# A change to a kernel

A Trainium2 kernel in Tile. Each change is traced through the code before it is run; then its result is given, and at the end why.

## The inputs

From the reference program:

~~~python
D_MODEL = 1024
BATCH = 1
SEQ = 512
DEPTH = 1
DEC_BATCH = 8
DEC_SEQ = 8
PAST_LEN = 2048
PAGE_SIZE = 128
N_HEADS = 8
N_KV_HEADS = 2
HEAD_DIM = 64
Q_GROUP = N_HEADS // N_KV_HEADS
WINDOW = 128
ATT_WIDTH = N_HEADS * HEAD_DIM
KV_WIDTH = N_KV_HEADS * HEAD_DIM
CHUNK = 128
SGU_WIDTH = D_MODEL // 2
SGU_GROUPS = 4
SGU_GROUP_DIM = SGU_WIDTH // SGU_GROUPS
N_BRANCH = 2
SPLITS = (ATT_WIDTH,
          ATT_WIDTH + KV_WIDTH,
          ATT_WIDTH + 2 * KV_WIDTH,
          ATT_WIDTH + 2 * KV_WIDTH + SGU_WIDTH,
          ATT_WIDTH + 2 * KV_WIDTH + 2 * SGU_WIDTH,
          ATT_WIDTH + 2 * KV_WIDTH + 2 * SGU_WIDTH + D_MODEL)
IN_WIDTH = ATT_WIDTH + 2 * KV_WIDTH + 2 * SGU_WIDTH + N_BRANCH * D_MODEL
PEER_HEADS = 8
PEER_N_KEYS = 128
PEER_N_EXPERTS = PEER_N_KEYS * PEER_N_KEYS
PEER_TOPK = 16
PEER_QDIM = 256
PEER_HALF = PEER_QDIM // 2
PEER_BLOCK = 256
PLE_DIM = 256
EPS = 1e-6
NEG_INF = -1e30
kernel_name = "hybrid_swa_sgu_peer_decoder_step"
~~~

The reference program's inputs, by name, type and shape:

~~~text
x_prompt: float32 [1, 512, 1024]
x_sample: float32 [8, 8, 1024]
cache_k: float32 [1, 8, 128, 2, 64]
cache_v: float32 [1, 8, 128, 2, 64]
p_prompt: float32 [1, 1, 512, 256]
p_sample: float32 [1, 8, 8, 256]
attn_norm_g: float32 [1, 1024]
w_in: float32 [1, 1024, 3840]
q_norm_g: float32 [1, 64]
k_norm_g: float32 [1, 64]
attn_sinks: float32 [1, 8]
sgu_norm_g: float32 [1, 512]
sgu_norm_b: float32 [1, 512]
sgu_w: float32 [1, 4, 128, 128]
sgu_b: float32 [1, 4, 128]
w_branch_a: float32 [1, 512, 1024]
w_branch_b: float32 [1, 512, 1024]
w_out: float32 [1, 1024, 1024]
ffn_norm_g: float32 [1, 1024]
peer_w_q: float32 [1, 1024, 2048]
peer_sub_keys: float32 [1, 8, 2, 128, 128]
peer_u: float32 [1, 16384, 1024]
peer_v: float32 [1, 16384, 1024]
ple_norm_g: float32 [1, 1024]
w_ple: float32 [1, 256, 1024]
w_ple_gate: float32 [1, 1024, 1024]
~~~

## The kernel

This version passes the check below.

~~~python
from contextlib import ExitStack
import concourse.bass as bass
import concourse.tile as tile
from concourse import mybir
from concourse._compat import with_exitstack
F32 = mybir.dt.float32
F32R = mybir.dt.float32r
BF16 = mybir.dt.bfloat16
U32 = mybir.dt.uint32
AF = mybir.ActivationFunctionType
ALU = mybir.AluOpType
AX = mybir.AxisListType
PSUM = bass.MemoryType.PSUM
DRAM = bass.MemoryType.DRAM
P = 128
D = 1024
NT = 576
NB = 384
KC = 8
NS = 64
NJ = 128
TB = 16
JB = 8
GP = [0.5, 0.0, 1.65]
G2 = (1.6, 2.0)
SPILL = set(range(2, 40, 2))
NSP = len(SPILL)
GT = (2.0, 3.5)
ONE = (1, 2)
TAIL0 = 112
TAIL1 = 122
S1_TOPK = (4, 9, 14)
TBK = 7
S1_END = 6
RING = 44
NXP = 24
S1_PRE = 33
TILES = [(512, 64), (0, 128), (128, 128), (256, 128), (384, 128)]
HALVES = (slice(0, 256), slice(256, 576))
EPS = 1e-6
STARTS = [0, 16, 24, 29, 33, 36, 38, 40, 42, 43, 44, 45, 46, 47, 48, 49]
@with_exitstack
def tile_decoder_step(ctx: ExitStack, tc: tile.TileContext, a, o):
    nc = tc.nc
    V, A, T, G, S = nc.vector, nc.scalar, nc.tensor, nc.gpsimd, nc.sync
    def pool(stack, name, bufs, side="left", **kw):
        return stack.enter_context(tc.tile_pool(name=name, bufs=bufs, side=side, reuse_waits="tile", **kw))
    const = pool(ctx, "const", 1)
    wp = pool(ctx, "wp", 2)
    dr = ctx.enter_context(tc.tile_pool(name="dr", bufs=1, space=DRAM))
    psM = ctx.enter_context(tc.tile_pool(name="psM", bufs=2, space=PSUM))
    def cload(name, shape, pl=None):
        t = (pl or const).tile(shape, F32, name="c_" + name, bufs=1)
        S.dma_start(t, a[name])
        return t
    def split(src, hi, lo):
        A.activation(hi, src, AF.Copy)
        V.tensor_sub(lo, src, hi.bitcast(F32))
    def load_block(src, shape=(P, KC, P)):
        raw = wp.tile(list(shape), F32, name="w_raw", bufs=4)
        S.dma_start(raw, src)
        hi = wp.tile(list(shape), F32R, name="w_hi", bufs=3)
        lo = wp.tile(list(shape), F32R, name="w_lo", bufs=3)
        with tc.high_priority(offset=1000):
            split(raw, hi, lo)
        return hi, lo
    def tform(ps, w, x, wk=0, nk=KC):
        n, i = 3 * nk, 0
        for k in range(nk):
            for wi, xi in ((0, 0), (0, 1), (1, 0)):
                mark_pe[0] = T.matmul(ps, lhsT=w[wi][:, wk + k, :], rhs=x[xi][k], start=i == 0,
                                   stop=i == n - 1)
                i += 1
    mark_pe = [None]
    def after(ins, earlier):
        tc.add_manual_dep(ins.ins, earlier.ins.name, mybir.DependencyInfo(
            mybir.DependencyClass.NoSync, mybir.DependencyReason.DATA), reason="pace")
    def mm():
        return psM.tile([P, 512], F32, name="mm")
    eps = const.tile([P, 3], F32, name="eps")
    V.memset(eps[:, 0:1], EPS)
    V.memset(eps[:, 1:2], 64.0 * EPS)
    ones = const.tile([P, P], F32, name="ones")
    V.memset(ones, 1.0)
    x1d = dr.tile([KC, P, NB], F32, name="x1d")
    pld = dr.tile([NT, D], F32, name="pld")
    ad = dr.tile([NSP, P, NB], F32, name="ad")
    gd = dr.tile([NJ // JB, P, NB // TB, JB, TB], F32, name="gd")
    psBs = ExitStack()
    psB = psBs.enter_context(tc.tile_pool(name="psB", bufs=2, space=PSUM))
    c4s, e1s, e2s = ExitStack(), ExitStack(), ExitStack()
    xp = pool(ctx, "xp", 4, "right")
    c4 = pool(c4s, "c4", 7, "right")
    e1 = pool(e1s, "e1", 2, "right")
    e2 = pool(e2s, "e2", 2, "right")
    def f4(dt=F32):
        return c4.tile([P, 4, NT], dt, name="c4")
    def x4():
        return xp.tile([P, 4, NT], F32R, name="x4")
    def f8(mk, *args):
        t = [mk(*args), mk(*args)]
        return [t[k // 4][:, k % 4, :] for k in range(KC)]
    def tt():
        return e1.tile([P, NT], F32, name="t", bufs=3)
    def bank(tag):
        return psB.tile([P, 512], F32, name=tag)
    def joint(w, x, out, wk=0, nk=KC, bk=mm):
        for cols in HALVES:
            ps = bk()[:, :cols.stop - cols.start]
            tform(ps, w, [[xi[k][:, cols] for k in range(nk)] for xi in x], wk, nk)
            out(ps, cols)
    def sumsq():
        tot = e1.tile([P, NT], F32, name="rstd", bufs=1)
        def add(k, x):
            sq = tt() if k else tot
            A.activation(sq, x, AF.Square)
            if k:
                V.tensor_tensor(tot, tot, sq, op=ALU.add)
            if k == KC - 1:
                A.activation(eps[:, 2:3], sq[:, 0:1], AF.Sqrt)
        return tot, add
    def rstd_cols(tot, rs):
        ps = bank("sc")
        for c0, r in TILES:
            for p0 in range(0, P, r):
                T.matmul(ps[p0:p0 + r, c0 // P:c0 // P + 1], lhsT=tot[:, c0:c0 + r], rhs=ones[:, 0:1],
                         start=True, stop=True)
        A.activation(rs, ps[:, 0:5], AF.Sqrt, scale=1.0 / D, bias=eps[:, 0:1])
        V.reciprocal(rs, rs)
    def rstd_rows(tot, bk):
        rs = e1.tile([P, 5], F32, name="rs", bufs=1)
        rstd_cols(tot, rs)
        for cols in HALVES:
            rstd = bk()[:, :cols.stop - cols.start]
            for c in range(cols.start, cols.stop, P):
                r = min(P, NT - c)
                dg = e1.tile([P, P], F32, name="pw", bufs=3)
                A.activation(dg[:r, :r], ident[:r, :r], AF.Copy, scale=rs[:r, c // P:c // P + 1])
                T.matmul(rstd[:, c - cols.start:c - cols.start + r], lhsT=ones[:r, :], rhs=dg[:r, :r],
                         start=True, stop=True)
            yield cols, rstd
    vecs = cload("vecs", [P, 18])
    xT = f8(f4)
    for k in range(KC):
        S.dma_start(xT[k], a["xT"][k])
        if k == 1:
            first = load_block(a["w_in"][0])
    ident = cload("ident", [P, P])
    xn = (f8(x4), f8(x4))
    tot, add = sumsq()
    for k in range(KC):
        with tc.high_priority(offset=500):
            add(k, xT[k])
        A.activation(xn[0][k], xT[k], AF.Copy, scale=vecs[:, k:k + 1])
        V.scalar_tensor_tensor(xn[1][k], xT[k], vecs[:, k:k + 1], xn[0][k].bitcast(F32),
                               op0=ALU.mult, op1=ALU.subtract)
    rn = e1.tile([P, NT], F32, name="rn", bufs=1)
    with tc.high_priority(offset=500):
        for cols, ps in rstd_rows(tot, lambda: bank("sc")):
            A.activation(rn[:, cols], ps, AF.Copy)
    def w_chunk(c, dst, out):
        def scaled(ps, cols):
            with tc.high_priority(offset=1000):
                V.tensor_tensor(dst[:, cols], ps, rn[:, cols], op=ALU.mult)
            out(cols)
        joint(load_block(a["w_in"][c]) if c else first, xn, scaled)
    kraw, vTr = tt(), tt()
    w_chunk(0, kraw, lambda cols: None)
    bo = cload("blockones", [P, P], e2)
    bo2 = cload("bo2", [P, 2])
    ident2 = cload("ident2", [P, NS])
    sinkp = cload("sink_p", [P, 8])
    sinks = cload("sink_s", [P, 4])
    trilT = cload("trilT", [P, P], e2)
    maskS = cload("maskS", [NS, NS], e2)
    tabs = cload("tabs", [P, 48])
    iota = cload("iota", [P, P])
    cst = const.tile([P, 3, 16], BF16, name="cst")
    V.tensor_copy(cst.rearrange("p a b -> p (a b)"), tabs)
    ksq = tt()
    A.activation(ksq, kraw, AF.Square)
    w_chunk(1, vTr, lambda cols: None)
    kT = e2.tile([P, NT], F32, name="kT", bufs=1)
    rk = e1.tile([P, NT], F32, name="rstd", bufs=1)
    for cols in HALVES:
        pk = bank("pv")[:, :cols.stop - cols.start]
        T.matmul(pk, lhsT=bo, rhs=ksq[:, cols], start=True, stop=True)
        A.activation(rk[:, cols], pk, AF.Sqrt, scale=1.0 / 64, bias=eps[:, 0:1])
        V.reciprocal(rk[:, cols], rk[:, cols])
    V.scalar_tensor_tensor(kT, kraw, vecs[:, 17:18], rk, op0=ALU.mult, op1=ALU.mult)
    S.dma_start(o["k"], kT[:, 384:])
    qT = f4()
    rq = e2.tile([P, 4, 4, 2], F32, name="rq", bufs=1)
    rqs = e2.tile([P, 2, 2], F32, name="rqs", bufs=1)
    qs = e2.tile([P, 2, 4, 4, 8], F32, name="qs", bufs=1)
    qsq = e2.tile([P, 2, 4, 4, 8], F32, name="qsq", bufs=1)
    vt = e2.tile([P, 5, P], F32, name="vt", bufs=1)
    pq = bank("sc")
    prev = []
    def q_sums(g, sq):
        for b in range(4):
            c0 = (b * 4 + g) * 2
            T.matmul(pq[:, c0:c0 + 2], lhsT=sq[:, b * P:(b + 1) * P], rhs=bo2, start=True, stop=True)
        A.activation(qsq[:, :, :, g, :], sq[:, 512:].rearrange("p (u b t) -> p u b t", u=2, b=4), AF.Copy)
        A.activation(qs[:, :, :, g, :], qT[:, g, 512:].rearrange("p (u b t) -> p u b t", u=2, b=4), AF.Copy)
    for g in range(4):
        sq = tt()
        def q_out(cols):
            A.activation(qT[:, g, cols], sq[:, cols], AF.Copy, scale=vecs[:, 16:17])
            A.activation(sq[:, cols], sq[:, cols], AF.Square)
        w_chunk(2 + g, sq, q_out)
        if g == 0:
            pv = bank("pt")
            for t in range(4):
                T.transpose(out=pv[:, t * P:(t + 1) * P], in_=vTr[:, t * P:(t + 1) * P], identity=ident)
            A.activation(vt[:, 0:4, :], pv.rearrange("p (t c) -> p t c", t=4), AF.Copy)
            pv = bank("pt")
            T.transpose(out=pv[:NS, 0:P], in_=vTr[:, 512:], identity=ident)
            A.activation(vt[:NS, 4, :], pv[:NS, 0:P], AF.Copy)
            S.dma_start(o["v"][0:P], vt[:, 3, :])
            S.dma_start(o["v"][P:], vt[:NS, 4, :])
        else:
            q_sums(*prev)
        prev = (g, sq)
    biasp = e2.tile([P, 8, 256], BF16, name="b8", bufs=1)
    V.tensor_copy(biasp[:, 0, 0:1], kT[:, 0:1])
    G.dma_start(biasp, a["bias_p"])
    biass = e2.tile([P, 4, 192], BF16, name="b4", bufs=1)
    V.tensor_copy(biass[:, 0, 0:1], kT[:, 0:1])
    G.dma_start(biass, a["bias_s"])
    ckT = e2.tile([P, 8, P], F32, name="ld4")
    S.dma_start(ckT, a["cache_kT"])
    cv = e2.tile([P, 8, P], F32, name="ld4")
    S.dma_start(cv, a["cache_v"])
    def softmax(s, nk, sink):
        mx = e2.tile([P, 4], F32, name="mx")
        V.tensor_reduce(mx, s[:, :, :nk], axis=AX.X, op=ALU.max)
        V.tensor_tensor(mx, mx, sink, op=ALU.max)
        es = e2.tile([P, 4], F32, name="es")
        V.tensor_sub(es, sink, mx)
        nm = e2.tile([P, 4], F32, name="nm")
        V.tensor_scalar(nm, mx, -1.0, None, op0=ALU.mult)
        A.activation(es, es, AF.Exp)
        sm = e2.tile([P, 4], F32, name="sm")
        for i in range(4):
            A.activation(s[:, i, :nk], s[:, i, :nk], AF.Exp, bias=nm[:, i:i + 1],
                         accum_out=sm[:, i:i + 1])
        V.tensor_tensor(sm, sm, es, op=ALU.add)
        V.reciprocal(sm, sm)
        for i in range(4):
            V.tensor_scalar(s[:, i, :nk], s[:, i, :nk], sm[:, i:i + 1], None, op0=ALU.mult)
    def scores_p(b, kv):
        nk = 256 if b else P
        kc0 = (b - 1) * P if b else 0
        pr = slice(kv * 64, kv * 64 + 64)
        s = e2.tile([P, 4, 256], F32, name="s", bufs=3)
        for gg in range(2):
            sps = bank("sc").rearrange("p (b c) -> p b c", b=2)
            for g in (2 * gg, 2 * gg + 1):
                T.matmul(sps[:, g % 2, :nk], lhsT=qT[pr, g, b * P:(b + 1) * P], rhs=kT[pr, kc0:kc0 + nk],
                         start=True, stop=True)
            for g in (2 * gg, 2 * gg + 1):
                V.scalar_tensor_tensor(s[:, g, :nk], sps[:, g % 2, :nk], rq[:, b, g, kv:kv + 1],
                                       biasp[:, kv * 4 + g, 256 - nk:], op0=ALU.mult, op1=ALU.add)
        softmax(s, nk, sinkp[:, kv * 4:kv * 4 + 4])
        return s
    def values_p(b, kv, s, pvs):
        nk = 256 if b else P
        t0 = b - 1 if b else 0
        pr = slice(kv * 64, kv * 64 + 64)
        for j in range(nk // P):
            pt = bank("pt")
            for g in range(4):
                T.transpose(out=pt[:, g * P:(g + 1) * P], in_=s[:, g, j * P:(j + 1) * P], identity=ident)
            pT = e2.tile([P, 512], F32, name="pT")
            A.activation(pT, pt, AF.Copy)
            T.matmul(pvs[pr, :], lhsT=vt[:, t0 + j, pr], rhs=pT, start=j == 0, stop=j == nk // P - 1)
        if kv:
            A.activation(qT[:, :, b * P:(b + 1) * P], pvs.rearrange("p (g t) -> p g t", g=4), AF.Copy)
    def scores_s():
        s = e2.tile([P, 4, 256], F32, name="s", bufs=3)
        for kv in range(2):
            pr = slice(kv * 64, kv * 64 + 64)
            sps = bank("sc").rearrange("p (b c) -> p b c", b=2)
            for u in range(2):
                i = kv * 2 + u
                for b in range(4):
                    T.matmul(sps[b * 32:(b + 1) * 32, u, :P],
                             lhsT=qs[pr, u, b].rearrange("p g t -> p (g t)"), rhs=ckT[pr, u * 4 + b, :],
                             start=True, stop=True)
                T.matmul(sps[:, u, P:192], lhsT=qs[pr, u].rearrange("p b g t -> p (b g t)"),
                         rhs=kT[pr, 512:], start=True, stop=True)
                V.scalar_tensor_tensor(s[:, i, :192], sps[:, u, :192], rqs[:, u, kv:kv + 1], biass[:, i, :],
                                       op0=ALU.mult, op1=ALU.add)
        softmax(s, 192, sinks)
        return s
    def values_s(s):
        pT = e2.tile([P, 512], F32, name="pT")
        pt = bank("pt")
        for i in range(4):
            T.transpose(out=pt[:, i * P:(i + 1) * P], in_=s[:, i, :P], identity=ident)
        A.activation(pT, pt, AF.Copy)
        pTn = e2.tile([P, 512], F32, name="pT")
        pt = bank("pt")
        for i in range(4):
            T.transpose(out=pt[:NS, i * P:(i + 1) * P], in_=s[:, i, P:192], identity=ident)
        A.activation(pTn[:NS], pt[:NS], AF.Copy)
        pvs = bank("pv")
        for kv in range(2):
            pr = slice(kv * 64, kv * 64 + 64)
            for u in range(2):
                i = kv * 2 + u
                T.matmul(pvs[pr, u * P:(u + 1) * P], lhsT=vt[:NS, 4, pr], rhs=pTn[:NS, i * P:(i + 1) * P],
                         start=True, stop=False)
                for b in range(4):
                    T.matmul(pvs[pr, u * P + b * 32:u * P + (b + 1) * 32], lhsT=cv[:, u * 4 + b, pr],
                             rhs=pT[:, i * P + b * 32:i * P + (b + 1) * 32], start=False, stop=b == 3)
        for u in range(2):
            pview = pvs[:, u * P:(u + 1) * P].rearrange("p (b g t) -> p g b t", b=4, g=4)
            cols = slice(512 + u * 32, 512 + (u + 1) * 32)
            A.activation(qT[:, :, cols].rearrange("p g (b t) -> p g b t", b=4), pview, AF.Copy)
    def attention():
        q_sums(*prev)
        A.activation(rq.rearrange("p n g k -> p (n g k)"), pq[:, :32], AF.Sqrt, bias=eps[:, 1:2])
        V.reciprocal(rq, rq)
        for u in range(2):
            T.matmul(pq[:, 32 + 2 * u:34 + 2 * u], lhsT=qsq[:, u].rearrange("p b g t -> p (b g t)"),
                     rhs=bo2, start=True, stop=True)
        A.activation(rqs.rearrange("p u k -> p (u k)"), pq[:, 32:36], AF.Sqrt, bias=eps[:, 1:2])
        V.reciprocal(rqs, rqs)
        yield
        s = scores_s()
        yield
        nxt = scores_p(0, 0)
        values_s(s)
        items = [(b, kv) for b in range(4) for kv in range(2)]
        for i, (b, kv) in enumerate(items):
            yield
            s = nxt
            if i + 1 < len(items):
                nxt = scores_p(*items[i + 1])
            if kv == 0:
                pvs = bank("pv")
            values_p(b, kv, s, pvs)
    def sgu():
        lng = e2.tile([P, 1024], F32, name="ld4")
        S.dma_start(lng, a["sgu_gb"])
        sgb = e2.tile([P, 4, 192], F32, name="sgb", bufs=1)
        S.dma_start(sgb, a["sgu_b"])
        wmT = e2.tile([P, 4, P], F32, name="wmT", bufs=1)
        S.dma_start(wmT, a["sgu_wT"])
        V.tensor_tensor(wmT, wmT, trilT[:, None, :].to_broadcast([P, 4, P]), op=ALU.mult)
        wmS = e2.tile([NS, 4, NS], F32, name="wmS", bufs=1)
        S.dma_start(wmS, a["sgu_wS"])
        V.tensor_tensor(wmS, wmS, maskS[:, None, :].to_broadcast([NS, 4, NS]), op=ALU.mult)
        for b in range(5):
            yield
            samp = b == 4
            r = NS if samp else P
            cols = slice(b * P, b * P + r)
            pt = bank("pt")
            for g in range(4):
                T.transpose(out=pt[:r, g * P:(g + 1) * P], in_=svT[:, g, cols], identity=ident)
            st = e2.tile([P, 6], F32, name="bst")
            V.bn_stats(st[:r], pt[:r])
            mv = e2.tile([P, 2], F32, name="bmv")
            V.bn_aggr(mv[:r], st[:r])
            rs = e2.tile([P, 1], F32, name="brs")
            A.activation(rs[:r], mv[:r, 1:2], AF.Sqrt, bias=eps[:r, 0:1])
            V.reciprocal(rs[:r], rs[:r])
            vn = e2.tile([P, 512], F32, name="vn", bufs=1)
            V.tensor_scalar(vn[:r], pt[:r], mv[:r, 0:1], rs[:r], op0=ALU.subtract, op1=ALU.mult)
            V.tensor_tensor(vn[:r], vn[:r], lng[:r, 0:512], op=ALU.mult)
            V.tensor_tensor(vn[:r], vn[:r], lng[:r, 512:], op=ALU.add)
            if samp:
                S.dma_start(o["vn"][P:], vn[:NS])
            elif b == 3:
                S.dma_start(o["vn"][0:P], vn)
            yield
            pm = bank("sc")
            pmv = pm[:, :4 * r].rearrange("p (g t) -> p g t", g=4)
            for g in range(4):
                T.matmul(pmv[:, g, :], lhsT=vn[:r, g * P:(g + 1) * P],
                         rhs=wmS[:, g, :] if samp else wmT[:, g, :], start=True, stop=True)
            m = e2.tile([P, 4, P], F32, name="m", bufs=1)
            V.tensor_tensor(m[:, :, :r], pmv, sgb[:, :, P:] if samp else sgb[:, :, 0:P], op=ALU.add)
            V.tensor_tensor(suT[:, :, cols], m[:, :, :r], suT[:, :, cols], op=ALU.mult)
    def side():
        yield from attention()
        yield from sgu()
    def ple(tiles):
        wl_ = [load_block(a["w_ple"][k], (P, D)) for k in range(2)]
        for c0, r in tiles:
            pt = e1.tile([P, 2, P], F32, name="pw", bufs=3)
            S.dma_start(pt[:, :, :r], a["pT"][:, :, c0:c0 + r])
            ph, pl = (e1.tile([P, 2, P], F32R, name="pw", bufs=3) for _ in range(2))
            split(pt[:, :, :r], ph[:, :, :r], pl[:, :, :r])
            for hh in range(2):
                ps = bank("pv")
                i = 0
                for k in range(2):
                    for xi, wi in ((ph, 0), (ph, 1), (pl, 0)):
                        T.matmul(ps[:r], lhsT=xi[:, k, :r], rhs=wl_[k][wi][:, hh * 512:(hh + 1) * 512],
                                 start=i == 0, stop=i == 5)
                        i += 1
                st = e1.tile([P, 512], F32, name="st")
                A.activation(st[:r], ps[:r], AF.Copy)
                S.dma_start(pld[c0:c0 + r, hh * 512:(hh + 1) * 512], st[:r])
    svT, suT = f4(), f4()
    sg4 = []
    sgs = []
    work = side()
    for i in range(24):
        if i < 8:
            t, g = (svT, suT)[i // 4], i % 4
            z = t[:, g, :]
            w_chunk(6 + i, z, lambda cols: A.activation(z[:, cols], z[:, cols], AF.Gelu_apprx_tanh))
        else:
            c, br = divmod(i - 8, 2)
            if (i - 8) % 4 == 0:
                sg4.append(f4())
            sg = sg4[-1][:, (i - 8) % 4, :]
            w_chunk(14 + 8 * br + c, sg, lambda cols: A.activation(sg[:, cols], sg[:, cols], AF.Sigmoid))
            sgs.append(sg)
        next(work, None)
    for _ in work:
        pass
    ah, al, mh, ml = x4(), x4(), x4(), x4()
    for g in range(4):
        split(qT[:, g, :], ah[:, g, :], al[:, g, :])
    for g in range(4):
        split(suT[:, g, :], mh[:, g, :], ml[:, g, :])
    e2s.close()
    ple(TILES[:3])
    ahl = [[t[:, g, :] for g in range(4)] for t in (ah, al)]
    mhl = [[t[:, g, :] for g in range(4)] for t in (mh, ml)]
    hs = ([], [])
    for c in range(KC):
        w = load_block(a["w_br"][c])
        for i, (x, k0_) in enumerate(((ahl, 0), (mhl, 4))):
            sg = sgs[2 * c + i]
            joint(w, x, lambda ps, cols: V.tensor_tensor(sg[:, cols], sg[:, cols], ps, op=ALU.mult), k0_, 4,
                  (mm, lambda: bank("sc"))[i])
        ga = tt()
        V.tensor_tensor(ga, sgs[2 * c], sgs[2 * c + 1], op=ALU.add)
        if c % 4 == 0:
            h4 = [f4(F32R), f4(F32R)]
        for h, t in zip(hs, h4):
            h.append(t[:, c % 4, :])
        split(ga, hs[0][c], hs[1][c])
    gp = pool(ctx, "gp", 2)
    rows = ExitStack()
    rowp = pool(rows, "rowp", 5)
    def row(shape=(P, D), dt=F32):
        return rowp.tile(list(shape), dt, name="row")
    x1 = f8(f4)
    xg = (f8(x4), f8(x4))
    tot, add = sumsq()
    for c in range(KC):
        w = load_block(a["w_out"][c])
        xc = tt()
        S.dma_start(xc, a["xT"][c])
        joint(w, hs, lambda ps, cols: V.tensor_tensor(x1[c][:, cols], ps, xc[:, cols], op=ALU.add))
        S.dma_start(x1d[c], x1[c][:, P:512])
        gcol = vecs[:, 8 + c:9 + c]
        A.activation(xg[0][c], x1[c], AF.Copy, scale=gcol)
        V.scalar_tensor_tensor(xg[1][c], x1[c], gcol, xg[0][c].bitcast(F32), op0=ALU.mult, op1=ALU.subtract)
        if c:
            add(c - 1, x1[c - 1])
    add(KC - 1, x1[KC - 1])
    ple(TILES[3:])
    tilesA = TILES[:2]
    accs, xrs, ixs, gts = [], [], [], []
    rs2 = const.tile([P, 5], F32, name="rs2")
    rstd_cols(tot, rs2)
    grow = row()
    S.dma_start(grow, a["ffn_g"])
    for c0, r in tilesA:
        acc_t = gp.tile([P, D], F32, name="acc")
        xr_t = gp.tile([P, D], F32, name="xr")
        if r == NS:
            V.memset(acc_t[NS:], 0.0)
        for hh in range(2):
            hs = slice(hh * 512, (hh + 1) * 512)
            pt = bank("pt")
            for k in range(4):
                x1k = x1[hh * 4 + k][:, c0:c0 + r]
                T.transpose(out=pt[:r, k * P:(k + 1) * P], in_=x1k, identity=ident)
                if r == NS:
                    T.matmul(pt[NS:, k * P:(k + 1) * P], lhsT=x1k, rhs=ident, start=True, stop=True)
            A.activation(acc_t[:r, hs], pt[:r], AF.Copy)
            V.scalar_tensor_tensor(xr_t[:, hs], pt, rs2[:, c0 // P:c0 // P + 1], grow[:, hs],
                                   op0=ALU.mult, op1=ALU.mult)
        accs.append(acc_t)
        xrs.append(xr_t)
    e1s.close()
    c4s.close()
    xds = ExitStack()
    xdp = pool(xds, "xd", 2, "right")
    xn2 = [xdp.tile([P, KC, NB], F32R, name="xd") for _ in range(2)]
    tqs = ExitStack()
    tq = pool(tqs, "tq", 2)
    tks = ExitStack()
    tk = pool(tks, "tk", 1, "right")
    rn2 = tq.tile([P, NB], F32, name="rn2", bufs=1)
    def norm_row():
        ps = bank("pt")[:, :NB]
        for b in range(3):
            dg = tq.tile([P, P], F32, name="dg")
            A.activation(dg, ident, AF.Copy, scale=rs2[:, b + 1:b + 2])
            T.matmul(ps[:, b * P:(b + 1) * P], lhsT=ones, rhs=dg, start=True, stop=True)
        A.activation(rn2, ps, AF.Copy)
    def norm_x(k):
        xc = tq.tile([P, NB], F32, name="xc")
        S.dma_start(xc, x1d[k])
        V.scalar_tensor_tensor(xc, xc, vecs[:, 8 + k:9 + k], rn2, op0=ALU.mult, op1=ALU.mult)
        split(xc, xn2[0][:, k, :], xn2[1][:, k, :])
    TOPK = ((4, 4), (0, 8), (1, 8), (2, 8), (3, 8))
    top = [tk.tile([P, 2, 8, 16], F32, name="top", bufs=5) for _ in TOPK]
    tix = [tk.tile([P, 2, 8, 16], U32, name="tix", bufs=5) for _ in TOPK]
    scs = [None]
    def key_scores(h, c, qp, sk):
        ps = bank("sc")
        sc = tq.tile([P, 4, P], F32, name="sc")
        for b in range(4):
            T.matmul(ps[:, b * P:(b + 1) * P], lhsT=qp[:, b * P:(b + 1) * P], rhs=sk, start=True, stop=True)
        if h < 4:
            scs[0] = bank("pv")[:, 0:P]
        T.matmul(scs[0][h // 4 * NS:(h // 4 + 1) * NS], lhsT=qp[:, 512:], rhs=sk, start=True, stop=True)
        A.activation(sc, ps.rearrange("p (t n) -> p t n", t=4), AF.Copy)
        todo = [(ti, h, sc[:, b, :]) for ti, (b, _) in enumerate(TOPK) if b < 4]
        if h >= 4:
            ss_ = tq.tile([P, P], F32, name="scs")
            A.activation(ss_, scs[0], AF.Copy)
            todo.insert(0, (0, h - 4, ss_))
        for ti, h_, src in todo:
            m8, i8 = top[ti][:, c, h_, :], tix[ti][:, c, h_, :]
            sc2 = tq.tile([P, P], F32, name="sc2")
            V.max(m8[:, 0:8], src)
            V.match_replace(out=sc2, in_to_replace=m8[:, 0:8], in_values=src, imm_value=-3e38)
            V.max(m8[:, 8:16], sc2)
            V.max_index(i8[:, 0:8], m8[:, 0:8], src)
            V.max_index(i8[:, 8:16], m8[:, 8:16], sc2)
    def retrieve(ti, idx_out):
        nh = TOPK[ti][1]
        n = nh * 16
        s0, s1 = top[ti][:, 0, :nh], top[ti][:, 1, :nh]
        def new(name, shape, dt=BF16, pl=tk, **kw):
            t = pl.tile([P, 8] + list(shape), dt, name=name, **kw)
            return t[:, :nh]
        cand = new("cand", [50], F32, bufs=1)
        for ai, nb in ((0, 16), (1, 8), (2, 5), (3, 4), (4, 3)):
            st = STARTS[ai]
            V.tensor_tensor(cand[:, :, st:st + nb], s0[:, :, ai:ai + 1].to_broadcast([P, nh, nb]),
                            s1[:, :, 0:nb], op=ALU.add)
        V.tensor_tensor(cand[:, :, 36:42].rearrange("p h (x y) -> p h x y", x=3),
                        s0[:, :, 5:8][:, :, :, None].to_broadcast([P, nh, 3, 2]),
                        s1[:, :, 0:2][:, :, None, :].to_broadcast([P, nh, 3, 2]), op=ALU.add)
        V.tensor_tensor(cand[:, :, 42:50], s0[:, :, 8:16], s1[:, :, 0:1].to_broadcast([P, nh, 8]), op=ALU.add)
        yield
        best = new("best", [16], F32)
        pos = new("pos", [16], U32)
        for h in range(nh):
            if h == 4:
                yield
            c2 = tk.tile([P, 50], F32, name="c2")
            V.max(best[:, h, 0:8], cand[:, h, :])
            V.match_replace(out=c2, in_to_replace=best[:, h, 0:8], in_values=cand[:, h, :], imm_value=-3e38)
            V.max(best[:, h, 8:16], c2)
            V.max_index(pos[:, h, 0:8], best[:, h, 0:8], cand[:, h, :])
            V.max_index(pos[:, h, 8:16], best[:, h, 8:16], c2)
        def spread(src):
            sp = new("sp", [16, 16], bufs=1)
            A.activation(sp.rearrange("p h k a -> p (h k) a"),
                         src.rearrange("p h k -> p (h k)")[:, :, None].to_broadcast([P, n, 16]), AF.Copy)
            return sp
        def tab(i):
            return cst[:, i, :][:, None, :].to_broadcast([P, n, 16])
        def flat(t):
            return t.rearrange("p h k a -> p (h k) a")
        def lookup(name, ge, in1, is_flat, levels):
            t = new("pr", [16, 16], bufs=1)
            if is_flat:
                V.tensor_tensor(flat(t), flat(ge), in1, op=ALU.mult)
            else:
                V.tensor_tensor(t, ge, in1, op=ALU.mult)
            e = new(name, [16], F32, bufs=2).rearrange("p h k -> p (h k)")
            w = 16
            for _ in range(levels):
                w //= 2
                u = new("l%d" % w, [16, w], bufs=1)
                V.tensor_tensor(flat(u), flat(t)[:, :, 0:w], flat(t)[:, :, w:2 * w], op=ALU.add)
                t = u
            if w > 2:
                V.tensor_reduce(e, flat(t), axis=AX.X, op=ALU.add)
            else:
                V.tensor_tensor(e, flat(t)[:, :, 0], flat(t)[:, :, 1], op=ALU.add)
            return e
        yield
        posp = spread(pos)
        ib = tk.tile([P, 2, 8, 16], BF16, name="ib")
        A.activation(ib[:, :, :nh], tix[ti][:, :, :nh], AF.Copy)
        d0 = new("d0", [16])
        A.activation(d0[:, :, 0:1], ib[:, 0, :nh, 0:1], AF.Copy)
        V.tensor_tensor(d0[:, :, 1:16], ib[:, 0, :nh, 1:16], ib[:, 0, :nh, 0:15], op=ALU.subtract)
        ge = new("ge", [16, 16], bufs=1)
        V.tensor_tensor(flat(ge), flat(posp), tab(0), op=ALU.is_ge)
        stv = lookup("stv", ge, tab(1), True, 3)
        yield
        bb = new("bb", [16])
        V.tensor_tensor(bb.rearrange("p h k -> p (h k)"), pos.rearrange("p h k -> p (h k)"), stv, op=ALU.subtract)
        bbp = spread(bb)
        e0 = lookup("e0", ge, d0[:, :, None, :].to_broadcast([P, nh, 16, 16]), False, 1)
        gt = new("gate", [16], F32, gp if idx_out else tk, bufs=2)
        V.tensor_tensor(gt, best, best[:, :, 0:1].to_broadcast([P, nh, 16]), op=ALU.subtract)
        b_ = TOPK[ti][0]
        A.activation(gt, gt, AF.Exp, scale=rs2[:, b_:b_ + 1])
        den = tk.tile([P, 8], F32, name="den")[:, :nh]
        V.tensor_reduce(den, gt, axis=AX.X, op=ALU.add)
        V.reciprocal(den, den)
        V.tensor_tensor(gt, gt, den[:, :, None].to_broadcast([P, nh, 16]), op=ALU.mult)
        yield
        eq = new("ge", [16, 16], bufs=1)
        V.tensor_tensor(flat(eq), flat(bbp), tab(2), op=ALU.is_equal)
        e1 = lookup("e1", eq, ib[:, 1, :nh][:, :, None, :].to_broadcast([P, nh, 16, 16]), False, 3)
        gtf = gt.rearrange("p h k -> p (h k)")
        if not idx_out:
            found[ti] = e0, e1, gtf
            return
        idx = gp.tile([P, P], U32, name="idx")
        V.scalar_tensor_tensor(idx[:, :n], e1, 128.0, e0, op0=ALU.mult, op1=ALU.add)
        ixs.append(idx)
        gts.append(gtf)
    steps, mark, done = [], [None], [0]
    def gather(n, after):
        mark[0] = after
        for _ in range(n if steps else 0):
            next(steps[0], None)
            done[0] += 1
    def gather_row(table, ix):
        row_ = row()
        ins = G.indirect_dma_start(out=row_, out_offset=None, in_=table,
                                   in_offset=bass.IndirectOffsetOnAxis(ap=ix, axis=0))
        if mark[0] is not None:
            after(ins, mark[0])
        return row_
    def gather_steps():
        for ti, ns in ((0, NS), (1, P)):
            dots = gp.tile([P, P], F32, name="dots")
            wts = gp.tile([P, P], F32, name="wts")
            for s in range(ns):
                row_ = gather_row(a["peer_u"], ixs[ti][:, s:s + 1])
                V.scalar_tensor_tensor(row_, row_, 1.0, xrs[ti], op0=ALU.mult, op1=ALU.mult,
                                       accum_out=dots[:, s:s + 1])
                yield
            A.activation(wts[:, :ns], dots[:, :ns], AF.Gelu_apprx_tanh)
            V.tensor_tensor(wts[:, :ns], wts[:, :ns], gts[ti][:, :ns], op=ALU.mult)
            for s in range(ns):
                row_ = gather_row(a["peer_v"], ixs[ti][:, s:s + 1])
                V.scalar_tensor_tensor(accs[ti], row_, wts[:, s:s + 1], accs[ti], op0=ALU.mult, op1=ALU.add)
                yield
    prev = None
    for i in range(16):
        h, c = i // 4 + i % 2 * 4, i // 2 % 2
        w = load_block(a["peer_wq"][2 * h + c])
        sk = tq.tile([P, P], F32, name="sk")
        S.dma_start(sk, a["sub_kT"][2 * h + c])
        qp = tq.tile([P, NT], F32, name="qp")
        joint(w, xg, lambda ps, cols: A.activation(qp[:, cols], ps, AF.Copy))
        if i == 1:
            norm_row()
        if 3 <= i < 3 + KC:
            norm_x(i - 3)
        if prev:
            key_scores(*prev)
        prev = (h, c, qp, sk)
    key_scores(*prev)
    ewT = []
    acts = {}
    credit, phase = [0.0], [0]
    def pay(x):
        credit[0] += x
        n = int(credit[0])
        credit[0] -= n
        gather(n, mark_pe[0])
    j1 = 0
    nlive = 0
    acp = []
    xb = [[x[:, k, :] for k in range(KC)] for x in xn2]
    ds, aLs, sps = ExitStack(), ExitStack(), ExitStack()
    def stage1():
        nonlocal j1, nlive
        j = j1
        j1 += 1
        w = load_block(a["peer_uT"][j])
        ps = (mm() if j % 2 or phase[0] > 1 else bank("pv"))[:, :NB]
        tform(ps, w, xb)
        if j in SPILL:
            act = held_x[-1][:, sorted(SPILL).index(j) % 6, :]
        else:
            n = nlive % RING
            nlive += 1
            act = held_x[n // 6][:, n % 6, :] if n < NXP - 6 else (
                acp[0][:, n - NXP + 6, :] if n < RING - 6 else held_x[-1][:, n - RING + 6, :])
        A.activation(act, ps, AF.Gelu_apprx_tanh)
        acts[j] = act
        if j in SPILL:
            S.dma_start(ad[sorted(SPILL).index(j)], act)
        pay(GP[phase[0]])
    def make_ew(e0, e1_, gtf):
        pt = bank("pt")
        for q, src in enumerate((e1_, gtf, e0)):
            t_ = T.transpose(out=pt[:, q * P:(q + 1) * P], in_=src, identity=ident)
            if not ewT:
                after(t_, mark_pe[0])
        ew = ep.tile([P, 4, P], F32, name="ew")
        A.activation(ew[:, 1:4, :], pt[:, 0:3 * P].rearrange("p (a b) -> p a b", a=3), AF.Copy)
        A.activation(ew[:, 0, :], pt[:, P:2 * P], AF.Copy, scale=-1.0)
        ewT.append(ew)
    found = {}
    tqs.close()
    held_x = [xp.tile([P, 6, NB], F32, name="x4") for _ in range(NXP // 6)]
    gs_s = ExitStack()
    ep = pool(gs_s, "ep", 2)
    gsp = pool(gs_s, "gsp", 2)
    def build_g(tb):
        ti, t0 = divmod(tb * TB, P)
        ew = ewT[ti]
        gs = gsp.tile([P, NJ, TB], F32, name="gs")
        for t4 in range(0, TB, 4):
            pt = psB.tile([P, 512], F32, name=("sc", "pt")[t4 // 4 % 2])
            oa = gsp.tile([P, 4, P], F32, name="oa", bufs=2)
            ob = gsp.tile([P, 4, P], F32, name="ob", bufs=2)
            c = t0 + t4
            if (tb * TB + t4) // 4 % ONE[1] < ONE[0]:
                for t in range(4):
                    A.activation(oa[:, t, :], iota, AF.Abs, scale=-1.0, bias=ew[:, 3, c + t:c + t + 1])
                    A.activation(oa[:, t, :], oa[:, t, :], AF.Relu, scale=ew[:, 0, c + t:c + t + 1],
                                 bias=ew[:, 2, c + t:c + t + 1])
                V.tensor_tensor(ob, iota[:, None, :].to_broadcast([P, 4, P]),
                                ew[:, 1, c:c + 4][:, :, None].to_broadcast([P, 4, P]), op=ALU.is_equal)
            else:
                V.tensor_tensor(oa, iota[:, None, :].to_broadcast([P, 4, P]),
                                ew[:, 3, c:c + 4][:, :, None].to_broadcast([P, 4, P]), op=ALU.is_equal)
                for t in range(4):
                    V.tensor_scalar(ob[:, t, :], iota, ew[:, 1, c + t:c + t + 1], ew[:, 2, c + t:c + t + 1],
                                    op0=ALU.is_equal, op1=ALU.mult)
            for t in range(4):
                T.matmul(pt[:, t * P:(t + 1) * P], lhsT=oa[:, t, :], rhs=ob[:, t, :], start=True, stop=True)
            A.activation(gs[:, :, t4:t4 + 4], pt.rearrange("p (t j) -> p j t", t=4), AF.Copy)
        S.dma_start(gd[:, :, tb].rearrange("c p j t -> p c (j t)"), gs.rearrange("p (c j) t -> p c (j t)", j=JB))
    for ti in range(3):
        for _ in retrieve(ti, ti < 2):
            if len(acts) < S1_TOPK[ti]:
                stage1()
        if ti == 0:
            steps.append(gather_steps())
        while len(acts) < S1_TOPK[ti]:
            stage1()
    phase[0] = 1
    rest_t = [retrieve(ti, False) for ti in (3, 4)]
    for tb in range(NB // TB):
        if tb == TBK:
            for i, r_ in enumerate(rest_t):
                for _ in r_:
                    pass
                make_ew(*found[5 - len(rest_t) + i])
            tks.close()
            acp.append(pool(aLs, "aL", 1, "right").tile([P, RING - NXP, NB], F32, name="aL"))
        if tb < TBK:
            goal = S1_TOPK[2] + (tb + 1) * (S1_PRE - S1_TOPK[2]) // TBK
        else:
            goal = S1_PRE + (tb - TBK + 1) * (NSP + RING - 1 - S1_END - S1_PRE) // (NB // TB - TBK)
        while len(acts) < goal:
            stage1()
        if tb == 0:
            make_ew(*found[2])
        build_g(tb)
        for _ in range(2):
            if rest_t and next(rest_t[0], 1) == 1:
                rest_t.pop(0)
                make_ew(*found[4 - len(rest_t)])
        pay(GT[tb >= TBK] if tb < 22 else 0)
    while nlive < RING - 1:
        stage1()
    phase[0] = 2
    gs_s.close()
    d2 = pool(ds, "d2", 2)
    gsp = pool(ds, "gsl", 2)
    psBs.close()
    psC = ctx.enter_context(tc.tile_pool(name="psC", bufs=6, space=PSUM, reuse_waits="tile"))
    oacc = [[psC.tile([P, 512], F32, name="oacc") for _ in range(2)] for _ in range(3)]
    pv_view = a["peer_v"].rearrange("(j i) d -> j i d", j=NJ)
    def add_x1(c):
        x1c = d2.tile([P, NB], F32, name="x1c", bufs=3)
        S.dma_start(x1c, x1d[c])
        for t in range(3):
            T.matmul(oacc[t][c // 4][:, (c % 4) * P:(c % 4 + 1) * P], lhsT=x1c[:, t * P:(t + 1) * P], rhs=ident,
                     start=False, stop=False)
    def tail_stat(ss, r):
        A.activation(ss[:r], ss[:r], AF.Sqrt, scale=1.0 / D, bias=eps[:r, 0:1])
        V.reciprocal(ss[:r], ss[:r])
    def tail_turn(xn3, r, xh, xl):
        for hh in range(2):
            ps = mm()[:, :4 * r].rearrange("p (k t) -> p k t", k=4)
            for k in range(4):
                T.transpose(out=ps[:, k, :], in_=xn3[:r, (hh * 4 + k) * P:(hh * 4 + k + 1) * P],
                            identity=ident[:r, :r])
            ks = slice(hh * 4, hh * 4 + 4)
            A.activation(xh[:, ks, :r], ps, AF.Copy)
            V.tensor_sub(xl[:, ks, :r], ps, xh[:, ks, :r].bitcast(F32))
    def tail_scale(x2, ss, r, xn3):
        V.scalar_tensor_tensor(xn3[:r], x2[:r], ss[:r], pg[:r], op0=ALU.mult, op1=ALU.mult)
    def tail_gate(w, xh, xl, r, ps):
        for k in range(KC):
            for xi, wi in ((xh, 0), (xh, 1), (xl, 0)):
                for hh in range(2):
                    T.matmul(ps[hh][:r], lhsT=xi[:, k, :r], rhs=w[k][wi][:, hh * 512:(hh + 1) * 512],
                             start=k == 0 and xi is xh and wi == 0, stop=k == KC - 1 and xi is xl)
    def tail_out(x2, r, c0, ps, sg, pl):
        S.dma_start(pl[:r], pld[c0:c0 + r])
        for hh in range(2):
            hs = slice(hh * 512, (hh + 1) * 512)
            A.activation(sg[:r, hs], ps[hh][:r], AF.Sigmoid)
            V.tensor_tensor(sg[:r, hs], sg[:r, hs], pl[:r, hs], op=ALU.mult)
            V.tensor_tensor(sg[:r, hs], sg[:r, hs], x2[:r, hs], op=ALU.add)
            S.dma_start(o["y"][c0:c0 + r, hs], sg[:r, hs])
    def gathered(ti):
        r = tilesA[ti][1]
        if r == NS:
            x2 = gp.tile([P, D], F32, name="xr")
            for hh in range(2):
                ps = mm()
                T.matmul(ps[:r], lhsT=ident2, rhs=accs[ti][:, hh * 512:(hh + 1) * 512], start=True, stop=True)
                A.activation(x2[:r, hh * 512:(hh + 1) * 512], ps[:r], AF.Copy)
        else:
            x2 = accs[ti]
        xn3 = spp[0].tile([P, D], F32, name="xn3")
        ss = gp.tile([P, 1], F32, name="ss")
        A.activation(xn3[:r], x2[:r], AF.Square, accum_out=ss[:r])
        tail_stat(ss, r)
        tail_scale(x2, ss, r, xn3)
        xhl = spp[0].tile([P, 2, KC, P], F32R, name="xhl")
        tail_turn(xn3, r, xhl[:, 0], xhl[:, 1])
        return x2, xhl[:, 0], xhl[:, 1], xn3, r, TILES[ti][0]
    held = []
    def stage2(t, j, wh, wl, vh, vl):
        ts = slice(t * P, (t + 1) * P)
        for wi, vi, last in ((wh, vh, 0), (wh, vl, 0), (wl, vh, 1)):
            for hh in range(2):
                mark_pe[0] = T.matmul(oacc[t][hh], lhsT=wi[:, ts], rhs=vi[:, hh * 512:(hh + 1) * 512],
                                      start=j == 0 and last == 0 and vi is vh, stop=j == NJ - 1 and last == 1)
    tails, spp, back = [], [], {}
    for j in range(NJ):
        if j + 2 in SPILL:
            back[j + 2] = d2.tile([P, NB], F32, name="x1c", bufs=3)
            S.dma_start(back[j + 2], ad[sorted(SPILL).index(j + 2)])
        if j and j - 1 not in SPILL and j1 < NJ:
            stage1()
        pay(G2[0] if j1 < NJ else G2[1])
        if j == TAIL0:
            aLs.close()
            xds.close()
            spp.append(pool(sps, "spare", 2, "right"))
            gather(max(0, P - done[0]), mark_pe[0])
            pg = gp.tile([P, D], F32, name="xr")
            S.dma_start(pg, a["ple_g"])
            tails.append(gathered(0))
        if j == TAIL1:
            gather(1000, mark_pe[0])
        if j == NJ - 2:
            tails.append(gathered(1))
        if j % JB == 0:
            gsl = gsp.tile([P, NB // TB, JB, TB], F32, name="gs")
            cuts = (0, 2, JB) if j == 0 else (0, JB)
            for q0, q1 in zip(cuts, cuts[1:]):
                S.dma_start(gsl[:, :, q0:q1, :], gd[j // JB][:, :, q0:q1, :])
        vw = load_block(pv_view[j], (P, D))
        wf = acts.pop(j)
        if j in SPILL:
            wf = back.pop(j)
        wfv = wf.rearrange("p (b t) -> p b t", t=TB)
        V.tensor_tensor(wfv, wfv, gsl[:, :, j % JB, :], op=ALU.mult)
        wh = d2.tile([P, NB], F32R, name="wh")
        wl = d2.tile([P, NB], F32R, name="wl")
        split(wf, wh, wl)
        held.append((j, wh, wl, *vw))
        if j != NJ - 2:
            for t in range(3):
                for hj in held:
                    stage2(t, *hj)
            held.clear()
        if max(SPILL) < j <= max(SPILL) + KC:
            add_x1(j - max(SPILL) - 1)
    ds.close()
    rows.close()
    tw = pool(ctx, "tw", 3)
    ws = []
    for k in range(3):
        ws.append(load_block(a["w_pg"][k], (P, D)))
    xs = []
    for t in range(3):
        x2 = tw.tile([P, D], F32, name="x2")
        xn3 = tw.tile([P, D], F32, name="xn3")
        ss = tw.tile([P, 2], F32, name="ss")
        for hh in range(2):
            hs = slice(hh * 512, (hh + 1) * 512)
            A.activation(xn3[:, hs], oacc[t][hh], AF.Square, accum_out=ss[:, hh:hh + 1])
            V.tensor_copy(x2[:, hs], oacc[t][hh])
        V.tensor_tensor(ss[:, 0:1], ss[:, 0:1], ss[:, 1:2], op=ALU.add)
        xs.append((x2, xn3, ss))
    for k in range(3, KC):
        raw = wp.tile([P, D], F32, name="w_raw", bufs=4)
        S.dma_start(raw, a["w_pg"][k])
        ws.append(tuple(tw.tile([P, D], F32R, name=nm, bufs=5) for nm in ("gh", "gl")))
        split(raw, *ws[k])
    for x2, xn3, ss in xs:
        tail_stat(ss[:, 0:1], P)
        tail_scale(x2, ss[:, 0:1], P, xn3)
    banks = [[mm(), mm()]] + [[psC.tile([P, 512], F32, name="oacc") for _ in range(2)] for _ in range(4)]
    def finish_tile(i, x2, xh, xl, sg, r, c0):
        tail_gate(ws, xh, xl, r, banks[i])
        tail_out(x2, r, c0, banks[i], sg, tw.tile([P, D], F32, name="pl"))
    finish_tile(0, *tails[1])
    for t, (x2, xn3, ss) in enumerate(xs):
        xhl = xp.tile([P, 2, KC, P], F32R, name="x4")
        xh, xl = xhl[:, 0], xhl[:, 1]
        tail_turn(xn3, P, xh, xl)
        tails.append((x2, xh, xl, xn3, P, TILES[2 + t][0]))
        if t == 0:
            finish_tile(1, *tails[0])
    for t in range(3):
        finish_tile(2 + t, *tails[2 + t])
    sps.close()
def _layout(i):
    import numpy as np
    f = np.float32
    r = {}
    x = np.concatenate([i["x_prompt"].reshape(512, D), i["x_sample"].reshape(64, D)], 0)
    r["xT"] = x.T.reshape(KC, P, NT)
    def blocks(w):
        n = w.shape[1] // P
        return w.reshape(-1, P, n, P).transpose(2, 1, 0, 3)
    w = i["w_in"][0]
    wq = w[:, :512].reshape(D, 2, 4, 64).transpose(0, 2, 1, 3).reshape(D, 512)
    r["w_in"] = np.concatenate([blocks(v) for v in (
        w[:, 512:640], w[:, 640:768], wq, w[:, 1280:1792], w[:, 768:1280], w[:, 1792:])], 0)
    wa = i["w_branch_a"][0].reshape(2, 4, 64, D).transpose(1, 0, 2, 3).reshape(512, D)
    r["w_br"] = blocks(np.concatenate([wa, i["w_branch_b"][0]], 0))
    r["w_out"] = blocks(i["w_out"][0])
    r["peer_wq"] = blocks(i["peer_w_q"][0])
    r["sub_kT"] = i["peer_sub_keys"][0].reshape(16, P, P).transpose(0, 2, 1)
    r["peer_u"] = i["peer_u"][0].reshape(P, NJ, D).transpose(1, 0, 2).reshape(-1, D)
    r["peer_uT"] = i["peer_u"][0].reshape(P, NJ, KC, P).transpose(1, 3, 2, 0)
    r["peer_v"] = i["peer_v"][0].reshape(P, NJ, D).transpose(1, 0, 2).reshape(-1, D)
    r["w_pg"] = i["w_ple_gate"][0].reshape(KC, P, D)
    r["w_ple"] = i["w_ple"][0].reshape(2, P, D)
    p = np.concatenate([i["p_prompt"].reshape(512, 256), i["p_sample"].reshape(64, 256)], 0)
    r["pT"] = p.T.reshape(2, P, NT).transpose(1, 0, 2)
    r["ffn_g"] = np.broadcast_to(i["ffn_norm_g"][0], (P, D))
    r["ple_g"] = np.broadcast_to(i["ple_norm_g"], (P, D))
    q2 = np.concatenate([i["q_norm_g"][0]] * 2)
    k2 = np.concatenate([i["k_norm_g"][0]] * 2)
    r["vecs"] = np.concatenate([i["attn_norm_g"][0].reshape(KC, P).T, i["ffn_norm_g"][0].reshape(KC, P).T,
                                q2[:, None], k2[:, None]], 1)
    r["sgu_gb"] = np.broadcast_to(np.concatenate([i["sgu_norm_g"][0], i["sgu_norm_b"][0]])[None], (P, D))
    sb = i["sgu_b"][0]
    r["sgu_b"] = np.broadcast_to(np.concatenate([sb, np.tile(sb[:, :8], (1, 8))], 1)[None], (P, 4, 192))
    sw = i["sgu_w"][0]
    r["sgu_wT"] = sw.transpose(2, 0, 1)
    r["sgu_wS"] = np.tile(sw[:, :8, :8].transpose(2, 0, 1), (8, 1, 8))
    r["cache_kT"] = i["cache_k"][0].transpose(2, 3, 0, 1).reshape(P, 8, P)
    r["cache_v"] = i["cache_v"][0].transpose(1, 0, 2, 3).reshape(P, 8, P)
    sk = i["attn_sinks"][0]
    r["sink_p"] = np.broadcast_to(sk[None], (P, 8))
    sr = np.tile(np.repeat(sk.reshape(2, 4), 8, 1), (1, 4))
    r["sink_s"] = np.stack([sr[0], sr[0], sr[1], sr[1]], 1)
    r["ident"] = np.eye(P, dtype=f)
    r["iota"] = np.broadcast_to(np.arange(P, dtype=f), (P, P))
    r["ident2"] = np.tile(np.eye(NS, dtype=f), (2, 1))
    hb = np.arange(P) // 64
    r["blockones"] = (hb[:, None] == hb[None]).astype(f)
    r["bo2"] = (hb[:, None] == np.arange(2)[None]).astype(f)
    n = np.arange(P)
    r["trilT"] = (n[:, None] <= n[None]).astype(f)
    m = np.arange(NS)
    r["maskS"] = ((m[:, None] // 8 == m[None] // 8) & (m[:, None] % 8 <= m[None] % 8)).astype(f)
    slopes = np.exp2(-np.arange(1, 9, dtype=f)).astype(f)
    dist = n[:, None] - np.arange(256)[None] + P
    ok = (dist >= 0) & (dist < P)
    r["bias_p"] = np.where(ok[:, None, :], -slopes[None, :, None] * dist[:, None, :].astype(f), f(-1e30)).astype(f)
    row = np.arange(P)
    rb, rg, rt = row // 32, (row // 8) % 4, row % 8
    bs = np.empty((P, 4, 192), f)
    for kv in range(2):
        for u in range(2):
            sl = slopes[kv * 4 + rg][:, None]
            d = (rt[:, None] - (np.arange(P)[None] - P)).astype(f)
            bs[:, kv * 2 + u, :P] = np.where(d < P, -sl * d, f(-1e30))
            dn = (rt[:, None] - m[None] % 8).astype(f)
            okn = (m[None] // 8 == (u * 4 + rb)[:, None]) & (dn >= 0)
            bs[:, kv * 2 + u, P:] = np.where(okn, -sl * dn, f(-1e30))
    r["bias_s"] = bs
    st = np.array(STARTS, f)
    r["tabs"] = np.broadcast_to(np.concatenate([st, np.diff(st, prepend=f(0)), np.arange(16, dtype=f)])[None], (P, 48))
    return {k: np.ascontiguousarray(v) for k, v in r.items()}
_OUTS = {"y": (NT, D), "k": (P, 192), "v": (192, P), "vn": (192, 512)}
def kernel(**inputs):
    import numpy as np
    import concourse.bacc as bacc
    from concourse.bass_utils import run_bass_kernel_spmd
    nc = bacc.Bacc("TRN2", target_bir_lowering=False, num_devices=1)
    arrays = _layout({k: np.asarray(v) for k, v in inputs.items()})
    a = {k: nc.dram_tensor(k, v.shape, mybir.dt.from_np(v.dtype), kind="ExternalInput").ap()
         for k, v in arrays.items()}
    o = {k: nc.dram_tensor("out_" + k, s, F32, kind="ExternalOutput").ap() for k, s in _OUTS.items()}
    with tile.TileContext(nc) as tc:
        tile_decoder_step(tc, a, o)
    res = run_bass_kernel_spmd(nc, [arrays], core_ids=[0]).results[0]
    y, k, v, vn = (res["out_" + n] for n in ("y", "k", "v", "vn"))
    k = k.T
    return (y[:512].reshape(1, 512, D), y[512:].reshape(8, 8, D),
            k[:P].reshape(1, 1, P, 2, 64), v[:P].reshape(1, 1, P, 2, 64),
            k[P:].reshape(1, 8, 8, 2, 64), v[P:].reshape(1, 8, 8, 2, 64),
            vn[:P].reshape(1, 1, P, 512), vn[P:].reshape(1, 8, 8, 512))
~~~

## The check

Each version is built for the chip and then run in the instruction-level simulator with its race detector on. The run must end, and the outputs must be finite and agree with the reference within bounds. A version can fail by a data race, a semaphore race, a deadlock, NaN or inf, wrong values, a read of memory that it has not written, or a refusal by the build. The simulator fills memory that was never written with NaN and refuses most reads of bytes that still belong to an earlier tile. Tile gives a tile its slot at its first write; tiles of one tag take their slots in the order in which the code first writes them, while other ready work may be reordered; a deadlock over slots is found when the kernel is built.

## Change 1, to the kernel above

~~~diff
--- before.py
+++ after.py
@@ -29,7 +29,7 @@
 ONE = (1, 2)
 TAIL0 = 112
 TAIL1 = 122
-S1_TOPK = (4, 9, 14)
+S1_TOPK = (4, 9, 13)
 TBK = 7
 S1_END = 6
 RING = 44
@@ -710,14 +710,13 @@
     def make_ew(e0, e1_, gtf):
         pt = bank("pt")
         for q, src in enumerate((e1_, gtf, e0)):
-            t_ = T.transpose(out=pt[:, q * P:(q + 1) * P], in_=src, identity=ident)
-            if not ewT:
-                after(t_, mark_pe[0])
+            T.transpose(out=pt[:, q * P:(q + 1) * P], in_=src, identity=ident)
         ew = ep.tile([P, 4, P], F32, name="ew")
         A.activation(ew[:, 1:4, :], pt[:, 0:3 * P].rearrange("p (a b) -> p a b", a=3), AF.Copy)
         A.activation(ew[:, 0, :], pt[:, P:2 * P], AF.Copy, scale=-1.0)
         ewT.append(ew)
     found = {}
+    g0 = const.tile([P, JB, TB], F32, name="g0")
     tqs.close()
     held_x = [xp.tile([P, 6, NB], F32, name="x4") for _ in range(NXP // 6)]
     gs_s = ExitStack()
@@ -748,6 +747,8 @@
             for t in range(4):
                 T.matmul(pt[:, t * P:(t + 1) * P], lhsT=oa[:, t, :], rhs=ob[:, t, :], start=True, stop=True)
             A.activation(gs[:, :, t4:t4 + 4], pt.rearrange("p (t j) -> p j t", t=4), AF.Copy)
+        if tb == NB // TB - 1:
+            A.activation(g0, gs[:, 0:JB, :], AF.Copy)
         S.dma_start(gd[:, :, tb].rearrange("c p j t -> p c (j t)"), gs.rearrange("p (c j) t -> p c (j t)", j=JB))
     for ti in range(3):
         for _ in retrieve(ti, ti < 2):
@@ -872,9 +873,10 @@
             tails.append(gathered(1))
         if j % JB == 0:
             gsl = gsp.tile([P, NB // TB, JB, TB], F32, name="gs")
-            cuts = (0, 2, JB) if j == 0 else (0, JB)
-            for q0, q1 in zip(cuts, cuts[1:]):
-                S.dma_start(gsl[:, :, q0:q1, :], gd[j // JB][:, :, q0:q1, :])
+            nb = NB // TB if j else NB // TB - 1
+            S.dma_start(gsl[:, :nb], gd[j // JB][:, :nb])
+            if j == 0:
+                A.activation(gsl[:, nb], g0, AF.Copy)
         vw = load_block(pv_view[j], (P, D))
         wf = acts.pop(j)
         if j in SPILL:
~~~

### Trace

1. The hunks in order.
   - `S1_TOPK` third entry 14 → 13: `stage1()` call counts, the `goal` values, gather credit.
   - `make_ew`: the NoSync edges from the first three transposes to `mark_pe[0]` go; PSUM tag `pt`, pool `ep`.
   - New `g0 = const.tile([P, JB, TB], F32, name="g0")`: 8*16*4 = 512 bytes per partition in pool `const`, left side.
   - `build_g`: at `tb == 23` a ScalarE copy `gs[:, 0:JB, :]` → `g0`.
   - Stage 2: the gsl load becomes one DMA of 23 blocks for j = 0 (24 otherwise), and block 23 is copied from `g0` by ScalarE.

2. Hunk 1, buffer indices. New goals for tb < 7 are `13 + (tb+1)*20//7`: 15, 18, 21, 24, 27, 30, 33. The old ones began 16, 19, and also end at 33. With j = 0..32 done, the spilled j are 2..32 even, 16 of them, so 17 are live. `n < NXP - 6` = 18 holds for n = 0..16, so `acp[0]` is not touched before it exists at tb = 7. Next, j = 33 takes n = 17, the last slot of `held_x[2]`. From tb = 7 the goals are unchanged and reach 33 + 23 = 56, and the `nlive < 43` loop ends at 62 as before. This closes.

3. Hunk 1, gathers. Can too few gather steps run before `x2` takes the fourth `xr` slot at TAIL0? That slot belonged to `xrs[1]`, whose last read is step 64 + 64 + 128 = 256. Credit after `steps` exists: 9 * 0.5 = 4.5; seven trips at 2.0 = 14; fifteen at 3.5 = 52.5; total 71. In stage 2, `stage1()` runs 66 times at 1.65 = 108.9 and ends at j = 85; j = 0..84 pay 1.6 = 136; j = 85..112 pay 2.0 = 56. The sum is about 371.9, above 256. `gather(1000, ...)` at 122 would complete any rest of the 384. The half credit lost does no harm.

4. Hunk 2. The removed edges are `mybir.DependencyClass.NoSync`, with the reason "pace". Do the transposes still wait for their data? `src` comes from `found[2]`, whose writers are tracked tiles `e0`, `e1_`, `gtf`, and the bank is a tracked `pt` tile. The data and bank waits do not come from the removed call. The third `ew` still needs the slot of `ewT[0]`, read last by `build_g(7)`. The retrievals still take six `next` calls at two per trip, so it is made at tb = 5 as before. No new cycle comes from here.

5. Hunk 4, values. `gs` is `[P, NJ, TB]`, filled for t4 = 0, 4, 8, 12 before the new copy. The store sends `gs` row c*8+j to `gd[c, :, tb, j, :]`, so chunk 0 of tb = 23 is `gs[:, 0:8, :]`. `g0` has shape [P, 8, 16], matching. It is an SBUF to SBUF ScalarE copy, which that engine may do. `g0` is written once, and its only read comes later under the same name.

6. Hunk 5. For j = 0, `nb` = 23: the DMA writes blocks 0..22 and the copy writes `gsl[:, 23]`, shape [P, 8, 16]. Together all 24 blocks are written before `gsl[:, :, j % JB, :]` is read. For j = 8, 16, ..., 120, `nb` = 24 and the load is whole. The two writes at j = 0 are disjoint, and both are tracked for the VectorE product. The block of `gd` no longer read for chunk 0 is harmless; other blocks still come from DRAM tile `gd`, which has tracked writers. No fault in values or ordering.

7. Hunk 3, space. `const` is opened first on the left side and stays to the end; `wp` sits on top of it. Can 512 bytes more be held at the fullest moment? That is the attention phase: `const`, `wp`, `xp`, `c4`, `e1`, `e2` open together. Bytes per partition, each tile padded to 32:
   - `const` before: vecs 96, ident 512, ident2 256, bo2 32, sinks 32+32, tabs 192, iota 512, cst 96, eps 32, ones 512, rs2 32 = 2336.
   - `wp`: (4+3+3)*4096 = 40960.
   - `xp`: 4*9216 = 36864. `c4`: 7*9216 = 64512.
   - `e1`: t 6912, rstd 2304, rs 32, pw 3*1024 = 3072, rn 2304, st 4096 = 18720.
   - `e2`: blockones 512, trilT 512, maskS 256, kT 2304, rq 128, rqs 32, qs 1024, qsq 1024, vt 2560, b8 4096, b4 1536, ld4 8192, mx/es/nm/sm 256, s 12288, pT 4096, sgb 3072, wmT 2048, wmS 1024, bst/bmv/brs 192, vn 2048, m 2048 = 49248.
   - Sum: 2336 + 40960 + 36864 + 64512 + 18720 + 49248 = 212640.

8. The limit. The Trainium skill (SBUF) gives 224 KiB active less 16 KiB of DMA-descriptor scratch, about 208 KiB = 212992 bytes. The earlier version fits with 352 bytes left. With `g0` the sum is 213152, which is 160 bytes over.

9. Does `g0` count during attention, though its first write is in `build_g(23)`? Slots are given at first write, but `const` lies below `wp` on the left side and `wp` never closes. A pool range that begins under another live pool has to hold all its tags from the time it is placed. `rs2` is already such a late tile. If a late tile could instead take any free hole, the addition would fit; the printed lines do not fully settle this.

10. The other phases, for completeness, with `g0` included.
   - G build with `tk` open: 208544 + 512 = 209056.
   - Stage 2, left: const 2336, wp 40960, gp 20544, rowp 20480, d2 10752, gsl 24576. Right: xp 36864, xd 24576, aL 30720. Sum 211808 + 512 = 212320, below 212992.
   - The tail is about 203700.

   Only the attention phase overflows.

11. Weighing. The dataflow of `g0` is complete, the gather count has ample margin, and the removed edges only paced the schedule. The only fault found is the space in pool `const`: 160 bytes past the limit at the attention peak, met while the kernel is built. The forecast is a refusal for lack of SBUF, with real doubt about how a late tile of an early pool is charged and about the exact limit.

Verdict before the run: the build refuses it (chance of passing: 37 in 100).

### Result

The version was refused by the build.

~~~text
ValueError: Not enough space for pool "e2" with 48.09375 kb per partition, max_allocated=0 in MemoryType.SB. There was 47.78125 kb per partition left
  Pool allocated at kernel.py:47
  line 1020, in kernel: tile_decoder_step(tc, a, o)
~~~

## Trying a fix

Steps 7 and 9 found this: `g0` in `const` is charged from the first tile on. The message gives pool `e2` 48.09375 kb, step 7's 49248 bytes, against 47.78125 kb or 48928 left, so the shortfall is 320 bytes, above step 8's 160. A repair must remove 320; a later pool removes all 512.

~~~diff
--- before.py
+++ after.py
@@ -717,5 +717,5 @@
         ewT.append(ew)
     found = {}
-    g0 = const.tile([P, JB, TB], F32, name="g0")
+    g0 = gp.tile([P, JB, TB], F32, name="g0", bufs=1)
     tqs.close()
     held_x = [xp.tile([P, 6, NB], F32, name="x4") for _ in range(NXP // 6)]
~~~

`gp` opens after `e2s.close()` and lives to the end, so attention returns to its earlier 212640 bytes, while `g0` still spans `build_g(23)` to j = 0. The message implies a ceiling near 212832. With `g0` in `gp`, the branch phase with `c4` and `e1` needs 204928, the G build 209056 and stage 2 212320, leaving 512. `bufs=1` matters, since the pool default of 2 would use that up. A fault in schedule or values hidden by the refusal remains possible, though none was found. Chance of passing: 85 in 100.

The patched version passed the check.

The pass confirms that `g0` fits and computes rightly once it leaves `const`, with the rest of the change intact; hunks 1 and 2 were not tested alone, and the patched version was not run on a chip. The patch cures the fault. Two points of the try need care. The 204928 bytes belong to the output projection after the branch loop, where `gp` and `rowp` are open beside `c4` and `e1`. With the default of two buffers stage 2 would come to 212832 bytes, exactly the ceiling inferred from the message, so `bufs=1` keeps a margin but is not shown to be needed. It gives up none of the change and adds no order; `gp` merely holds 512 bytes more until the end. By the same sums `rowp` with `bufs=1`, open until stage 2 ends, would be another place; it was not run.

## Why change 1 failed

A pool's whole size must fit when it is placed, and a tile of a pool that is still open counts there even if its first write comes far later. The message gives the first half; the second follows from its sums and from the patched version, which differs only in the pool that holds `g0`. Before the change, `e2` was placed with 192 bytes to spare.

On a chip. The build refuses this version, so no program exists and nothing reaches a chip.

The trace in hindsight. Steps 7 to 9 decided it, and the cause was the right one.

Step 8 is false at "The earlier version fits with 352 bytes left": it was 192. It is false again at "160 bytes over", repeated in step 11 as "160 bytes past the limit": the message gives 320. The listed pools outside `e2` sum to 163,904 with `g0`, so 212,832 bytes were available rather than 212992; the printed lines do not explain those 160.

Step 9 left open how a late tile is charged, and the result settles it: `g0` counts during attention. The patched version keeps the shorter `S1_TOPK`, the removed edges and the `g0` copies, which agrees with steps 2 to 6.

To carry over. When a change adds a tile with a tag of its own to a pool, add its padded bytes times its buffers to the fullest phase in which that pool is open, even if the tile is first written much later.
